# A change to a kernel

A Trainium2 kernel in raw Bass. Each change is traced through the code before it is run; then its result is given, and at the end why.

## The inputs

From the reference program:

~~~python
D_MODEL = 1024
BATCH = 1
SEQ = 256
DEPTH = 2
MEM_LEN = 256
CONV_CH = D_MODEL // 4
CONV_WIDTH = 31
CONV_PAD = (CONV_WIDTH - 1) // 2
DIFF_HEADS = 4
DIFF_W = D_MODEL // 2
DIFF_DV = DIFF_W // DIFF_HEADS
DIFF_DH = DIFF_DV // 2
DIFF_QK_W = DIFF_HEADS * 2 * DIFF_DH
MEM_HEADS = 4
MEM_W = D_MODEL // 4
MEM_DH = MEM_W // MEM_HEADS
MIX_W = CONV_CH + DIFF_W + MEM_W
IN_W = 2 * CONV_CH + 2 * DIFF_QK_W + DIFF_W + MEM_W
D_FF = 4 * D_MODEL
N_BUCKETS = 32
MAX_DISTANCE = 128
Q_BLOCK = 128
ALPHA = (2.0 * DEPTH) ** 0.25
BETA = (8.0 * DEPTH) ** -0.25
LN_EPS = 1e-5
DEPTH_2 = 1
CHUNK = 64
EPS = 1e-6
ATTN_HEADS = 16
HEAD_DIM = 64
Q_RANK = 256
KV_RANK = 128
IDX_HEADS = 16
IDX_DIM = 64
TOPK_MAX = 256
NUM_BUCKETS = 32
D_INNER = 2 * D_MODEL
SSD_HEADDIM = 64
SSD_HEADS = D_INNER // SSD_HEADDIM
SSD_GROUPS = 8
D_STATE = 128
CONV_W = 4
CONV_DIM = D_INNER + 2 * SSD_GROUPS * D_STATE
D_FF_2 = -(-8 * D_MODEL // (3 * 256)) * 256
IN_COLS = int(sum(IN_SIZES))
def setup_inputs(seed=0):
    out = dict(first_inputs(seed))
    for name, value in second_inputs(seed + 1).items():
        if name != "x":
            out[name + "_2"] = value
    return out
def setup_inputs(seed=0):
    import zlib
    import numpy as np
    out = dict(_drawn_inputs(seed))
    spreads = {}
    factors = {'conv_b': 7.12,
     'conv_ln_g': 8.0,
     'conv_ln_b': 8.0,
     'lambda_q1': 3.715,
     'lambda_k1': 3.048,
     'lambda_q2': 4.105,
     'lambda_k2': 4.213,
     'diff_norm_g': 8.0,
     'post_norm_mix_2': 3.797,
     'pre_norm_ffn_2': 2.833,
     'post_norm_ffn_2': 4.113,
     'q_norm_2': 5.859,
     'kv_norm_2': 8.0,
     'rel_bias_2': 4.253,
     'kidx_norm_2': 6.589,
     'conv_b_2': 8.0,
     'd_skip_2': 3.568,
     'ssd_norm_2': 4.002}
    for name, (base, spread) in spreads.items():
        noise = np.random.default_rng([zlib.crc32(name.encode()), seed]).standard_normal(out[name].shape)
        drawn = base * np.exp(spread * noise) if base else spread * noise
        out[name] = __import__('jax').numpy.asarray(drawn.astype(out[name].dtype))
    for name, factor in factors.items():
        out[name] = (out[name] * factor).astype(out[name].dtype)
    return out
~~~

## The kernel

This version passes the check below. Parts that the changes do not touch are left out, as marked.

~~~python
from contextlib import ExitStack
import numpy as np
import concourse.bass as bass
from concourse import mybir
ALU = mybir.AluOpType
ACT = mybir.ActivationFunctionType
F32 = mybir.dt.float32
I32 = mybir.dt.int32
X = mybir.AxisListType.X
P = 128
T = 256
TT = T // P
D = 1024
DC = D // P
DEPTH = 2
FF = 4 * D
FC = FF // P
TAPS = 31
PAD = TAPS // 2
ALPHA = (2.0 * DEPTH) ** 0.25
LN_EPS = 1e-5
RMS_EPS = 1e-6
RING = 3
ACCS = 4
UCOLS = 512
UROWS = 8
LAYER_UNITS = 30
ADA_AFTER = range(1, 7)
ADA_FIRST = 10
LAYER_ACCS = 44
ACT_STEPS = 4
DVE_STEPS = 150
STEPS = 12
DIFF_STEPS = 8
HEAD_ACCS = 16
LAYER_ROWS = {"b_in": (0, 18), "conv_b": (18, 2), "conv_ln_g": (20, 2), "conv_ln_b": (22, 2), "b_out": (24, 8),
              "ln1_g": (32, 8), "ln1_b": (40, 8), "ln2_g": (48, 8), "ln2_b": (56, 8), "diff_norm_g": (64, 1),
              "conv_w": (65, 62)}
SHARED_ROWS = {"emb_ln_g": (0, 8), "emb_ln_b": (8, 8), "ada_b_2": (16, 48), "pre_norm_mix_2": (64, 8),
               "post_norm_mix_2": (72, 8), "pre_norm_ffn_2": (80, 8), "post_norm_ffn_2": (88, 8),
               "q_norm_2": (96, 2), "kv_norm_2": (98, 1), "ssd_norm_2": (99, 16), "c_2": (115, 8)}
def layer_units():
    units = [("w_mem_kv", 0, 8, 0, 512)]
    units += [("w_in", 0, 8, c, min(UCOLS, 2304 - c)) for c in range(0, 2304, UCOLS)]
    units += [("w_out", 0, 8, c, UCOLS) for c in range(0, D, UCOLS)]
    for j in range(FF // UCOLS):
        units += [("w_up", 0, 8, j * UCOLS, UCOLS)]
        if j in ADA_AFTER:
            units += [("ada_w_2", 0, 8, (j - ADA_AFTER[0]) * UCOLS, UCOLS)]
    units += [("w_down", k, 8, c, UCOLS) for c in range(0, D, UCOLS) for k in range(0, FC, UROWS)]
    assert len(units) == LAYER_UNITS
    return units
TAPS2 = 4
HEADS2 = 16
SSD_HEADS = 32
SSD_GROUPS = 8
INNER = 2 * D
FF2 = 2816
FC2 = FF2 // P
TOPK = 64
STEPS2 = 16
KEPT = 384
FLOOR = -3.0e38
OUT = -1.0e30
COL_Z, COL_XBC, COL_DT, COL_GA, COL_GB = 464, 2512, 6608, 6640, 7664
def block_units():
    def cols(name, first, n, kn=8):
        return [[(name, 0, kn, c, UCOLS, 0)] for c in range(first, first + n, UCOLS)]
# ... lines 69 to 78 left out
BLOCK_UNITS = block_units()
def arrived(n):
    before = 16 * DEPTH * LAYER_UNITS // RING
    return before + 16 * sum(len(BLOCK_UNITS[m]) for m in range(n % RING, n + 1, RING))
class Steps:
    def __init__(self, engine, semaphore, per_layer):
        self.engine, self.semaphore, self.per_layer = engine, semaphore, per_layer
        self.layer, self.n = 0, 0
    def start(self, layer):
        self.layer, self.n = layer, 0
    def begin_layers(self, layer):
        self.before, self.layer, self.n = self.n, layer, self.n
    def end_layers(self):
        assert self.n - self.before == self.per_layer, (self.n - self.before, "linked steps of a layer")
        self.layer, self.n = DEPTH, self.before
    def mark(self, ins):
        self.n += 1
        ins.then_inc(self.semaphore, 1)
    def sync(self, back=0):
        self.engine.wait_ge(self.semaphore, self.layer * self.per_layer + self.n - back)
    def link(self, ins):
        self.mark(ins)
        self.sync()
def build(nc, a, out, stop=None):
    with ExitStack() as ctx:
        def sb(name, shape, dt=F32):
            return ctx.enter_context(nc.sbuf_tensor(name, shape, dt))
        def sem(name):
            return ctx.enter_context(nc.semaphore(name))
# ... lines 108 to 118 left out
        ysq = sb("ysq", [P, DC, T])
# ... lines 120 to 180 left out
        sgb, gtmp, ya, yb = mid[:, 0:8, :], mid[:, 8:12, :], mid[:, 16:24, :], mid[:, 8:16, :]
# ... lines 182 to 204 left out
        strips = nc.dram_tensor("strips", (4 * P * 2 * T + T,), F32).ap()
        acc = [ctx.enter_context(nc.psum_tensor(f"acc{i}", [P, 2, T], F32)) for i in range(ACCS)]
        scr = [ctx.enter_context(nc.psum_tensor(f"scr{i}", [P, 2, T], F32)) for i in range(2)]
        ptb = ctx.enter_context(nc.psum_tensor("ptb", [P, 4, P], F32))
        pvb = ctx.enter_context(nc.psum_tensor("pvb", [P, 2, P], F32))
# ... lines 210 to 241 left out
        cb_full, cb_free, ab_full, d_ready, dexp_ready, m_ready = map(sem, (
            "cb_full", "cb_free", "ab_full", "d_ready", "dexp_ready", "m_ready"))
        gate_used, ys_ready, zy_ready, zsq_ready, gy_ready, mix2_ready = map(sem, (
            "gate_used", "ys_ready", "zy_ready", "zsq_ready", "gy_ready", "mix2_ready"))
# ... lines 246 to 248 left out
        def rows_of(name, dram):
            return dram.rearrange("(r p) -> r p", p=P)
# ... lines 251 to 309 left out
        SMALL_DMAS = 2 * len(LAYER_ROWS) + len(SHARED_ROWS) + 4
        @block.scalar
        def _(act):
# ... lines 313 to 333 left out
            def full():
                act.wait_ge(filled, steps.layer * LAYER_ACCS + bank[0] + 1)
                bank[0] += 1
                return acc[(bank[0] - 1) % ACCS]
# ... lines 338 to 346 left out
            act.wait_ge(drained, ACCS + 2)
            act.activation(silc[:, 0, :], pcol[:, 2, 115:123], ACT.Exp, scale=-1.0).then_inc(silc_exp, 1)
            for h in range(4):
                b = full()
                act.activation(offs[:, h, :], b[:, :, :], ACT.Copy).then_inc(drained, 1)
            act.wait_ge(lam_in, 16 * 5)
            act.wait_ge(le_ready, 1)
            act.activation(le[:, 1, :, :], le[:, 0, :, :], ACT.Exp).then_inc(lam_exp, 1)
            act.wait_ge(xnorm, 1)
            steps.link(act.activation(rs0[:, :], mv[:, :, 1], ACT.Ln, bias=LN_EPS))
            act.activation(rs0[:, :], rs0[:, :], ACT.Exp, scale=-0.5).then_inc(xnorm_exp, 1)
            for j in range(4):
                b = full()
                for i in range(2):
                    c = 2 * j + i
                    ins = act.activation(x[:, c, :], b[:, i, :], ACT.Identity, scale=pcol[:, 2, c:c + 1],
                                         bias=pcol[:, 2, 8 + c:9 + c])
                    ins.then_inc(drained if i else x_ready, 1)
            def exponentials(i):
                act.wait_ge(nm_ready, l * STEPS + i + 1)
                for j in range(2):
                    ins = act.activation(pr[:, i % 2, j, :], lg[:, i % 2, j, :], ACT.Exp, bias=nm[:, i % 2, j:j + 1],
                                         accum_out=zz[:, i % 2, j:j + 1])
                ins.then_inc(exp_done, 1)
            def weights_back(i, n):
                act.wait_ge(t_full, l * STEPS + i + 1)
                act.activation(pt[:, i % 2, 0:n, :], ptb[:, 0:n, :], ACT.Copy).then_inc(pt_ready, 1)
            def output_back(i):
                act.wait_ge(o_full, l * STEPS + i + 1)
                h, t = i // 2, i % 2
                dst = mixed[:, 2 + h, t * P:(t + 1) * P]
                if i < DIFF_STEPS:
                    ins = act.activation(dst, pvb[:, 0, :], ACT.Identity, bias=lcol[:, 2 + h:3 + h])
                else:
                    ins = act.activation(dst, pvb[:, 0, :], ACT.Copy)
                ins.then_inc(o_drained, 1)
                if i < DIFF_STEPS and t == 1:
                    act.wait_ge(o_drained, l * STEPS + i + 2)
                    act.activation(osq, mixed[:, 2 + h, :], ACT.Square).then_inc(osq_ready, 1)
            def slot(k):
                if k < STEPS:
                    exponentials(k)
                if 0 <= k - 1 < STEPS:
                    weights_back(k - 1, 2 if k - 1 < DIFF_STEPS else 4)
                if 0 <= k - 2 < STEPS:
                    output_back(k - 2)
            def residual(first):
                pass
            def norm_out(g0, b0, count):
                for c in range(DC):
                    act.wait_ge(yn_ready, count + c // 2 + 1)
                    act.activation(x[:, c, :], y[:, c, :], ACT.Identity, scale=pc[:, g0 + c:g0 + c + 1],
                                   bias=pc[:, b0 + c:b0 + c + 1]).then_inc(x_ready, 1)
            def statistics(which):
                b = full()
                act.activation(st[:, :, :], b[:, :, :], ACT.Copy).then_inc(drained, 1)
                act.wait_ge(var_ready, 2 * l + which + 1)
                steps.link(act.activation(stw[:, 0, :], stw[:, 0, :], ACT.Ln, bias=LN_EPS))
                act.activation(stw[:, 1, :], stw[:, 0, :], ACT.Exp, scale=-0.5).then_inc(rstd_ready, 1)
            def squares(which, j):
                act.wait_ge(y_ready, 8 * l + 4 * which + j + 1)
                act.activation(ysq[:, 2 * j:2 * j + 2, :], y[:, 2 * j:2 * j + 2, :], ACT.Square).then_inc(sq_ready, 1)
            with act.Fori(0, DEPTH) as l:
                steps.begin_layers(l)
                bank[0] = 0
                def full():
                    act.wait_ge(filled, l * LAYER_ACCS + HEAD_ACCS + bank[0] + 1)
                    bank[0] += 1
                    return acc[(bank[0] - 1) % ACCS]
                def biased(dst, src, col):
                    return act.activation(dst, src, ACT.Identity, bias=pc[:, col:col + 1])
# ... lines 418 to 444 left out
                for k in range(STEPS + 2):
# ... lines 446 to 452 left out
                    elif k in (4, 6, 8, 10):
# ... lines 454 to 456 left out
                        act.wait_ge(drained, l * LAYER_ACCS + HEAD_ACCS + ACCS + bank[0])
                        act.activation(rst[:, h % 2, :], rst[:, h % 2, :], ACT.Exp, scale=-0.5).then_inc(rms_ready, 1)
                    if k == 5:
                        b = full()
# ... lines 461 to 464 left out
                    if k == 7:
                        b = full()
                        act.activation(cst[:, 1, :], b[:, 0, :], ACT.Ln, bias=LN_EPS).then_inc(drained, 1)
                        act.wait_ge(drained, l * LAYER_ACCS + HEAD_ACCS + ACCS + bank[0])
                        act.activation(cst[:, 1, :], cst[:, 1, :], ACT.Exp, scale=-0.5).then_inc(cstat, 1)
                    if k == 9:
                        act.wait_ge(cnorm, l + 1)
# ... lines 472 to 475 left out
                        steps.sync()
                        act.activation(ce, ca, ACT.Exp, scale=-1.0).then_inc(cexp, 1)
                for j in range(4):
                    b = full()
# ... lines 480 to 504 left out
            DONE = HEAD_ACCS + ACCS + DEPTH * LAYER_ACCS
            def copied(dst, src, func=ACT.Copy, **more):
                act.activation(dst, src, func, **more).then_inc(drained, 1)
            def own_drain():
                act.wait_ge(drained, DONE + bank[0])
            def inverse_rms(eps=RMS_EPS):
                b = full()
                copied(stw[:, 0, :], b[:, 0, :], ACT.Ln, bias=eps)
                own_drain()
                act.activation(stw[:, 1, :], stw[:, 0, :], ACT.Exp, scale=-0.5).then_inc(rstd_ready, 1)
            def modulated(first, gain, shift):
                for c in range(DC):
                    act.wait_ge(yn_ready, first + c // 2 + 1)
                    act.activation(y[:, c, :], y[:, c, :], ACT.Identity, scale=mcol[:, gain, c:c + 1],
                                   bias=mod2[:, shift + c:shift + c + 1]).then_inc(h2_ready, 1)
            act.wait_ge(x_ready, 4 + 16 * DEPTH)
            act.wait_ge(consts2_in, 16 * 8)
            act.activation(expa[:, :], per_head[:, 1, :], ACT.Exp).then_inc(dt_exp, 1)
            for j in range(4):
                act.activation(ysq[:, 2 * j:2 * j + 2, :], x[:, 2 * j:2 * j + 2, :], ACT.Square).then_inc(xsq_ready, 1)
            inverse_rms()
            modulated(8 * DEPTH, 0, 0)
            b = full()
            copied(ql, b[:, :, :])
            own_drain()
            act.activation(latsq[0], ql, ACT.Square).then_inc(lat_sq, 1)
            b = full()
            copied(kvki, b[:, :, :])
            own_drain()
            act.activation(latsq[1], kvki, ACT.Square).then_inc(lat_sq, 1)
            b = full()
            copied(widx[:, :, :], b[:, :, 0:16], scale=16 ** -0.5 * 64 ** -0.5)
            b = full()
            copied(coef[:, :], b[:, 0, 0:HEADS2])
            for i in range(2):
                b = full()
                n = 2 - i
                copied(latr[i], b[:, 0:n, :], ACT.Ln, bias=RMS_EPS)
                own_drain()
                act.activation(latr[i], latr[i], ACT.Exp, scale=-0.5).then_inc(lat_rstd, 1)
            for ci in range(8):
                for t in range(TT):
                    b = full()
                    dst = bias2[:, t, :, :].rearrange("p h (g s) -> p s g h", g=4)[:, 8 * ci:8 * ci + 8]
                    copied(dst, b[:, :, :].rearrange("p a b -> p (a b)").rearrange("p (s g h) -> p s g h", s=8, g=4))
            b = full()
            copied(kvtok[:, :, :], b[:, 0, :].rearrange("p (t c) -> p t c", t=TT))
            for j in range(8):
                copied(q2[:, 2 * j:2 * j + 2, :], full()[:, :, :])
            for j in range(4):
                copied(qi2[:, 2 * j:2 * j + 2, :], full()[:, :, :])
            def index_relu(i):
                act.wait_ge(i_full, i + 1)
                if i >= 4:
                    act.wait_ge(relu_used, i - 3)
                act.activation(relu2[:, i % 4], scr[i % 2][:, :, :], ACT.Relu).then_inc(relu_ready, 1)
            def output_back2(i):
                act.wait_ge(o_full, DEPTH * STEPS + i + 1)
                t, j = i // 8, i % 8
                act.activation(q2[:, 2 * j:2 * j + 2, t * P:(t + 1) * P], pvb[:, :, :], ACT.Copy).then_inc(o_drained, 1)
            def slot2(k):
                if k < STEPS2:
                    exponentials(k)
                if 0 <= k - 1 < STEPS2:
                    weights_back(k - 1, 4)
                if 0 <= k - 2 < STEPS2:
                    output_back2(k - 2)
            for b2 in range(16):
                b = full()
                if b2 >= 2:
                    act.wait_ge(pre_used, b2 - 1)
                copied(pre[:, b2 % 2, :, TAPS2 - 1:], b[:, :, :])
                if b2 < 4:
                    for i in range(4 * b2, 4 * b2 + 4):
                        index_relu(i)
                if 6 <= b2 < 15:
                    slot2(2 * b2 - 12)
                    slot2(2 * b2 - 11)
            b = full()
            copied(dtv[:, :, :], b[:, :, 0:SSD_HEADS])
            act.wait_ge(dt_sum, 1)
            steps.link(act.activation(dte[:, :, :], dte[:, :, :], ACT.Exp, scale=-1.0))
            act.activation(dte[:, :, :], dte[:, :, :], ACT.Ln, bias=1.0).then_inc(dt_log, 1)
            for q in (2, 3, 0, 1):
                act.wait_ge(pre_used, 4 * (q + 1))
                act.activation(xbc[:, 8 * q:8 * q + 8, :], xbc[:, 8 * q:8 * q + 8, :], ACT.Silu).then_inc(silu_done, 1)
            act.preload_act_table_set("natural_log_exp_and_others")
            for j in range(4):
                copied(ysq[:, 2 * j:2 * j + 2, :], full()[:, :, :])
            for j in range(4):
                copied(ya[:, 2 * j:2 * j + 2, :], full()[:, :, :])
                if j == 1:
                    copied(acum[:, :, :], full()[:, :, 0:SSD_HEADS])
                if j == 3:
                    copied(acumT, full()[0:SSD_HEADS, 0, :])
            for t in range(TT):
                for j in range(4):
                    copied(xtok2[:, t, 512 * j:512 * j + 512], full()[:, :, :].rearrange("p a b -> p (a b)"))
            for g in range(SSD_GROUPS):
                for u in range(2):
                    act.wait_ge(d_ready, 2 * g + u + 1)
                    act.activation(dec[:, 2 * u:2 * u + 2, :], dec[:, 2 * u:2 * u + 2, :], ACT.Exp).then_inc(dexp_ready, 1)
                b = full()
                if g < 4:
                    copied(sgb[:, 2 * g:2 * g + 2, :], b[:, :, :], ACT.Sigmoid)
                else:
                    j = g - 4
                    if j >= 2:
                        act.wait_ge(gate_used, j - 1)
                    copied(gtmp[:, 2 * (j % 2):2 * (j % 2) + 2, :], b[:, :, :], ACT.Sigmoid)
                copied(ys[:, 2 * g:2 * g + 2, :], full()[:, :, :])
            def z_square(j):
                act.wait_ge(zy_ready, j + 1)
                act.activation(hid[:, 2 * j:2 * j + 2, :], ys[:, 2 * j:2 * j + 2, :], ACT.Square).then_inc(zsq_ready, 1)
            for j in range(8):
                b = full()
                if j >= 2:
                    act.wait_ge(zy_ready, j - 1)
                else:
                    act.wait_ge(ys_ready, SSD_GROUPS)
                copied(ztmp[:, j % 2], b[:, :, :], ACT.Silu)
                if j >= 1:
                    z_square(j - 1)
            z_square(7)
            for j in range(4):
                if j == 2:
                    inverse_rms()
                copied(yb[:, 2 * j:2 * j + 2, :], full()[:, :, :])
            for j in range(4):
                copied(y[:, 2 * j:2 * j + 2, :], full()[:, :, :])
                own_drain()
                act.activation(hid[:, 2 * j:2 * j + 2, :], y[:, 2 * j:2 * j + 2, :], ACT.Square).then_inc(msq_ready, 1)
            inverse_rms()
            for j in range(4):
                act.wait_ge(xres_ready, 2 * j + 2)
                act.activation(hid[:, 8 + 2 * j:10 + 2 * j, :], x[:, 2 * j:2 * j + 2, :], ACT.Square).then_inc(xsq_ready, 1)
            inverse_rms()
            modulated(8 * DEPTH + 8, 1, 24)
            for j in range(FC2 // 2):
                b = full()
                if j >= 2:
                    act.wait_ge(hf_ready, j - 1)
                copied(ztmp[:, j % 2], b[:, :, :], ACT.Silu)
                copied(hid2[:, 2 * j:2 * j + 2, :], full()[:, :, :])
            for j in range(4):
                copied(y[:, 2 * j:2 * j + 2, :], full()[:, :, :])
                own_drain()
                act.activation(ysq[:, 2 * j:2 * j + 2, :], y[:, 2 * j:2 * j + 2, :], ACT.Square).then_inc(msq_ready, 1)
            inverse_rms()
            for t in range(TT):
                for j in range(2):
                    b = full()
# ... lines 657 to 659 left out
        def _(dve):
            steps = Steps(dve, dve_seq, DVE_STEPS)
            tt, ts, stt = dve.tensor_tensor, dve.tensor_scalar, dve.scalar_tensor_tensor
            dve.sem_inc(s_free, 2)
            steps.mark(dve.memset(upad[:, :, :], 0.0))
# ... lines 665 to 671 left out
            steps.sync()
            steps.mark(ts(thr[:, :], thr[:, :], lo[:, 0:1], None, ALU.subtract))
            steps.mark(ts(posq, posq, 6, None, ALU.arith_shift_right))
            steps.mark(ts(post[:, :], post[:, :], 6, None, ALU.arith_shift_right))
            steps.sync()
            steps.link(dve.tensor_copy(postf[:, :], post[:, :]))
            for t in range(TT):
                steps.mark(ts(adm[:, t, :], posq, postf[:, t:t + 1], None, ALU.is_le))
            for i in range(2):
                half = slice(64 * i, 64 * i + 64)
                steps.mark(dve.tensor_copy(dskip[half, :], per_head[half, 2, :].rearrange("p (c i) -> p c i", i=2)[:, :, i]))
            dve.memset(kz[64:128, 0, :, :], 0.0).then_inc(zeroed, 1)
# ... lines 684 to 687 left out
            steps.sync()
            dve.tensor_reduce(le[:, 0, :, :], lpr[:, :, :].rearrange("p i (l d) -> p i l d", l=DEPTH), X, ALU.add)\
               .then_inc(le_ready, 1)
            dve.wait_ge(lam_exp, 1)
            steps.link(tt(lam[:, :, 0], le[:, 1, 1, :], le[:, 1, 0, :], ALU.subtract))
            steps.link(tt(lam[:, :, 0], lam[:, :, 0], lam[:, :, 3], ALU.subtract))
            steps.link(ts(lam[:, :, 1], lam[:, :, 0], 1.0, None, ALU.add))
            dve.wait_ge(silc_exp, 1)
            steps.link(ts(silc[:, 0, :], silc[:, 0, :], 1.0, None, ALU.add))
            steps.link(dve.reciprocal(silc[:, 0, :], silc[:, 0, :]))
            steps.link(tt(silc[:, 1, :], silc[:, 0, :], pcol[:, 2, 115:123], ALU.mult))
            dve.wait_ge(x_in, 16)
# ... lines 700 to 707 left out
            for t in range(TT):
                ts(xtok[:, t, :], xtok[:, t, :], mv[:, t, 0:1], rs0[:, t:t + 1], ALU.subtract, ALU.mult).then_inc(xtok_ready, 1)
            def logits(i):
                dve.wait_ge(s_full, l * STEPS + i + 1)
                if i < DIFF_STEPS:
                    bias = bias1[:, i:i + 1, :].broadcast_to([P, 2, T])
                    ins = stt(lg[:, i % 2, :, :], scr[i % 2][:, :, :], 64 ** -0.5, bias, ALU.mult, ALU.add)
                else:
                    ins = ts(lg[:, i % 2, :, :], scr[i % 2][:, :, :], 64 ** -0.5, None, ALU.mult)
                ins.then_inc(s_free, 1)
                dve.wait_ge(s_free, l * STEPS + i + 3)
                dve.tensor_reduce(nm[:, i % 2, :], lg[:, i % 2, :, :], X, ALU.max, negate=True).then_inc(nm_ready, 1)
            def attention(i, diff=False):
                dve.wait_ge(exp_done, l * STEPS + i + 1)
                s = i % 2
                steps.link(dve.reciprocal(rz[:, s, :], zz[:, s, :]))
                if diff:
                    steps.link(tt(rz[:, s, 1:2], rz[:, s, 1:2], lc[:, 0:1], ALU.mult))
                    steps.link(ts(at[:, s, 0, :], pr[:, s, 0, :], rz[:, s, 0:1], None, ALU.mult))
                    stt(at[:, s, 0, :], pr[:, s, 1, :], rz[:, s, 1:2], at[:, s, 0, :], ALU.mult, ALU.add)\
                        .then_inc(at_ready, 1)
# ... lines 729 to 732 left out
            def over(ap, n):
                return ap.unsqueeze(1).broadcast_to([P, n, T])
            def residual(j, value, count):
                dve.wait_ge(drained, value)
                pair = slice(2 * j, 2 * j + 2)
                stt(y[:, pair, :], x[:, pair, :], ALPHA, y[:, pair, :], ALU.mult, ALU.add).then_inc(y_ready, 1)
            def normalise(which, drained_value):
                dve.wait_ge(drained, drained_value)
                steps.link(tt(stw[:, 0, :], st[:, 0, :], st[:, 0, :], ALU.mult))
                tt(stw[:, 0, :], st[:, 1, :], stw[:, 0, :], ALU.subtract).then_inc(var_ready, 1)
                for j in range(4):
                    pair = slice(2 * j, 2 * j + 2)
                    steps.mark(tt(y[:, pair, :], y[:, pair, :], over(st[:, 0, :], 2), ALU.subtract))
                dve.wait_ge(rstd_ready, 2 * l + which + 1)
                for j in range(4):
                    pair = slice(2 * j, 2 * j + 2)
                    steps.sync(3 - j)
                    tt(y[:, pair, :], y[:, pair, :], over(stw[:, 1, :], 2), ALU.mult).then_inc(yn_ready, 1)
            dve.wait_ge(bias_in, 16 * 8)
            with dve.Fori(0, DEPTH) as l:
# ... lines 753 to 761 left out
                steps.sync()
                ts(lcol[:, 6:7], pc[:, 64:65], lc[:, 2:3], None, ALU.mult).then_inc(cur_ready, 1)
                dve.wait_ge(drained, done + 4)
                steps.link(ts(ce, ce, 1.0, None, ALU.add))
# ... lines 766 to 817 left out
            DONE = HEAD_ACCS + ACCS + DEPTH * LAYER_ACCS
            def bank_out(n):
                dve.wait_ge(drained, DONE + n)
            def times_rstd(dst, src, count):
                dve.wait_ge(rstd_ready, 2 * DEPTH + count)
                for j in range(4):
                    pair = slice(2 * j, 2 * j + 2)
                    tt(dst[:, pair, :], src[:, pair, :], over(stw[:, 1, :], 2), ALU.mult).then_inc(yn_ready, 1)
            dve.wait_ge(ada_back, DEPTH)
            steps.link(tt(mod2[:, :], mod[:, :, :].rearrange("p l c -> p (l c)"), pcol[:, 2, 16:64], ALU.add))
            steps.mark(stt(mcol[:, 0, :], mod2[:, 8:16], 1.0, pcol[:, 2, 64:72], ALU.add, ALU.mult))
            steps.mark(stt(mcol[:, 1, :], mod2[:, 32:40], 1.0, pcol[:, 2, 80:88], ALU.add, ALU.mult))
            steps.mark(tt(mcol[:, 2, :], mod2[:, 16:24], pcol[:, 2, 72:80], ALU.mult))
            steps.mark(tt(mcol[:, 3, :], mod2[:, 40:48], pcol[:, 2, 88:96], ALU.mult))
            steps.sync()
            times_rstd(y, x, 1)
            def bias_steps(ci):
                if ci >= 2:
                    dve.wait_ge(filled, HEAD_ACCS + DEPTH * LAYER_ACCS + 7 + 2 * (ci - 1))
                tt(steps_of[ci % 2], over(posqf[:, :], 8), thr[:, 8 * ci:8 * ci + 8].unsqueeze(2).broadcast_to([P, 8, T]),
                   ALU.is_le).then_inc(step_ready, 1)
            bank_out(2)
            bias_steps(0)
            bank_out(5)
            tt(blk[:, :, :], groups[:, :, :], coef[:, :].unsqueeze(1).broadcast_to([P, 4, HEADS2]), ALU.mult)\
                .then_inc(blk_ready, 1)
# ... lines 844 to 850 left out
            for i in range(2):
                half = slice(64 * i, 64 * i + 64)
                stt(kiz[half, i, :], kvki[half, 1, :], pcol[half, 4, 32:33], latr[1][half, 0, :], ALU.mult, ALU.mult)\
                    .then_inc(lat_ready, 1)
            for ci in range(2, 8):
                bias_steps(ci)
            def conv2(b2):
                bank_out(37 + b2)
                for i in range(2):
                    c = 2 * b2 + i
                    steps.mark(ts(xbc[:, c, :], pre[:, b2 % 2, i, 0:T], pcol[:, 3, c:c + 1], pcol[:, 4, c:c + 1], ALU.mult, ALU.add))
                for tap in range(1, TAPS2):
                    for i in range(2):
                        c = 2 * b2 + i
                        steps.sync(1)
                        ins = stt(xbc[:, c, :], pre[:, b2 % 2, i, tap:tap + T], pcol[:, 3, 32 * tap + c:32 * tap + c + 1],
                                  xbc[:, c, :], ALU.mult, ALU.add)
                        if tap == TAPS2 - 1 and i == 1:
                            ins.then_inc(pre_used, 1)
                        else:
                            steps.mark(ins)
            def index_scores(i):
                t, j = i // 8, i % 8
                dve.wait_ge(relu_ready, i + 1)
                for m in range(2):
                    h = 2 * j + m
                    w = widx[:, t, h:h + 1]
                    if h == 0:
                        ins = ts(isc[:, t, :], relu2[:, i % 4, m, :], w, None, ALU.mult)
                    else:
                        steps.sync()
                        ins = stt(isc[:, t, :], relu2[:, i % 4, m, :], w, isc[:, t, :], ALU.mult, ALU.add)
                    if m == 0:
                        steps.mark(ins)
                    else:
                        ins.then_inc(relu_used, 1)
                        dve.wait_ge(relu_used, i + 1)
            def select(t):
                steps.link(tt(isc[:, t, :], isc[:, t, :], adm[:, t, :], ALU.mult))
                steps.link(ts(adm[:, t, :], adm[:, t, :], 1.0, -FLOOR, ALU.subtract, ALU.mult))
                steps.link(tt(isc[:, t, :], isc[:, t, :], adm[:, t, :], ALU.add))
                src = isc
                for r in range(TOPK // 8):
                    steps.link(dve.max(top[:, t, :], src[:, t, :]))
                    steps.link(dve.match_replace(out=iwork[:, t, :], in_to_replace=top[:, t, :], in_values=src[:, t, :],
                                                 imm_value=FLOOR))
                    src = iwork
                steps.link(tt(adm[:, t, :], isc[:, t, :], iwork[:, t, :], ALU.is_equal))
                steps.link(ts(adm[:, t, :], adm[:, t, :], OUT, None, ALU.mult))
            def logits2(i):
                t, j = i // 8, i % 8
                dve.wait_ge(s_full, DEPTH * STEPS + i + 1)
                stt(lg[:, i % 2, :, :], scr[i % 2][:, :, :], P ** -0.5, bias2[:, t, 2 * j:2 * j + 2, :], ALU.mult, ALU.add)\
                    .then_inc(s_free, 1)
                dve.wait_ge(s_free, DEPTH * STEPS + i + 3)
                steps.link(tt(lg[:, i % 2, :, :], lg[:, i % 2, :, :], over(adm[:, t, :], 2), ALU.add))
                dve.tensor_reduce(nm[:, i % 2, :], lg[:, i % 2, :, :], X, ALU.max, negate=True).then_inc(nm_ready, 1)
            for b2 in range(16):
                conv2(b2)
                if b2 < 4:
                    for i in range(4 * b2, 4 * b2 + 4):
                        index_scores(i)
                if b2 in (4, 5):
                    select(b2 - 4)
                if 6 <= b2 < 15:
                    for k in (2 * b2 - 12, 2 * b2 - 11):
                        if k < STEPS2:
                            logits2(k)
                        if 0 <= k - 1 < STEPS2:
                            attention(k - 1)
            bank_out(53)
            dtb = per_head[:, 0:1, :].broadcast_to([P, TT, SSD_HEADS])
            steps.link(tt(dtv[:, :, :], dtv[:, :, :], dtb, ALU.add))
            stt(dte[:, :, :], dtv[:, :, :], -1.0, dtv[:, :, :], ALU.mult, ALU.max).then_inc(dt_sum, 1)
            dve.wait_ge(dt_log, 1)
            steps.link(stt(dtp[:, :, :], dtv[:, :, :], 0.0, dte[:, :, :], ALU.max, ALU.add))
            dve.wait_ge(dt_exp, 1)
            stt(da[:, :, :], dtp[:, :, :], -1.0, expa[:, :].unsqueeze(1).broadcast_to([P, TT, SSD_HEADS]), ALU.mult, ALU.mult)\
                .then_inc(da_ready, 1)
            bank_out(60)
            for g in range(SSD_GROUPS):
                dve.wait_ge(cb_full, g + 1)
                tt(cbm[:, g % 2, :], ptb[:, :, :].rearrange("p a b -> p (a b)")[:, 0:KEPT], tri[:, :], ALU.mult).then_inc(cb_free, 1)
                for u in range(2):
                    dve.wait_ge(ab_full, 2 * g + u + 1)
                    for m in range(2):
                        h = 4 * g + 2 * u + m
                        ts(dec[:, 2 * u + m, 0:T], scr[u][:, m, :], acum[:, 0, h:h + 1], 0.0, ALU.subtract, ALU.min)
                        ins = ts(dec[:, 2 * u + m, T:KEPT], scr[u][:, m, P:T], acum[:, 1, h:h + 1], 0.0, ALU.subtract, ALU.min)
                    ins.then_inc(d_ready, 1)
                dve.wait_ge(cb_free, g + 1)
                for u in range(2):
                    dve.wait_ge(dexp_ready, 2 * g + u + 1)
                    for m in range(2):
                        q = 2 * u + m
                        h = 4 * g + q
                        stt(mat[:, g % 2, q, 0:T], dec[:, q, 0:T], dtp[:, 0, h:h + 1], cbm[:, g % 2, 0:T], ALU.mult, ALU.mult)
                        ins = stt(mat[:, g % 2, q, T:KEPT], dec[:, q, T:KEPT], dtp[:, 1, h:h + 1], cbm[:, g % 2, T:KEPT],
                                  ALU.mult, ALU.mult)
                    ins.then_inc(m_ready, 1)
                if g >= 4:
                    j = g - 4
                    bank_out(71 + 2 * g + 1)
                    pair = slice(2 * j, 2 * j + 2)
                    tt(ya[:, pair, :], ya[:, pair, :], gtmp[:, 2 * (j % 2):2 * (j % 2) + 2, :], ALU.mult).then_inc(gate_used, 1)
                bank_out(71 + 2 * g + 2)
                for i in range(2):
                    c = 2 * g + i
                    ins = stt(ys[:, c, :], xbc[:, c, :], dskip[:, c:c + 1], ys[:, c, :], ALU.mult, ALU.add)
                    if i == 0:
                        steps.mark(ins)
                ins.then_inc(ys_ready, 1)
            steps.sync()
            dve.wait_ge(ys_ready, SSD_GROUPS)
            def gained(j):
                dve.wait_ge(zsq_ready, j + 1)
                for i in range(2):
                    c = 2 * j + i
                    ts(ys[:, c, :], ys[:, c, :], pcol[:, 2, 99 + c:100 + c], None, ALU.mult).then_inc(gy_ready, 1)
            for j in range(8):
                bank_out(88 + j)
                tt(ys[:, 2 * j:2 * j + 2, :], ys[:, 2 * j:2 * j + 2, :], ztmp[:, j % 2], ALU.mult).then_inc(zy_ready, 1)
                if j >= 1:
                    gained(j - 1)
            gained(7)
            dve.wait_ge(rstd_ready, 2 * DEPTH + 2)
            for j in range(4):
                pair = slice(2 * j, 2 * j + 2)
                steps.mark(tt(sgb[:, pair, :], sgb[:, pair, :], over(stw[:, 1, :], 2), ALU.mult))
            steps.sync()
            dve.wait_ge(gate_used, 4)
            for j in range(4):
                pair = slice(2 * j, 2 * j + 2)
                bank_out(96 + j if j < 2 else 97 + j)
                steps.link(tt(yb[:, pair, :], yb[:, pair, :], sgb[:, pair, :], ALU.mult))
                tt(ysq[:, pair, :], ya[:, pair, :], yb[:, pair, :], ALU.add).then_inc(mix2_ready, 1)
            def add_normalised(count, yn, gain, dst, done_sem):
                bank_out(count)
                times_rstd(y, y, yn)
                for c in range(DC):
                    dve.wait_ge(yn_ready, 8 * DEPTH + 4 * (yn - 2) + c // 2 + 1)
                    stt(dst[:, c, :], y[:, c, :], mcol[:, gain, c:c + 1], x[:, c, :], ALU.mult, ALU.add).then_inc(done_sem, 1)
            add_normalised(105, 3, 2, x, xres_ready)
            dve.wait_ge(xres_ready, DC)
            times_rstd(y, x, 4)
            for j in range(FC2 // 2):
                bank_out(108 + 2 * j)
                pair = slice(2 * j, 2 * j + 2)
                tt(hid2[:, pair, :], hid2[:, pair, :], ztmp[:, j % 2], ALU.mult).then_inc(hf_ready, 1)
            add_normalised(132, 5, 3, y, fin_ready)
        @block.tensor
        def _(pe):
# ... lines 1003 to 1005 left out
            def mm(dst, w, m, start, stop):
                ins = pe.matmul(dst, w, m, start=start, stop=stop, skip_group_check=True)
                if to_release[0] and not stop:
                    to_release[0] -= 1
                    ins.then_inc(used, 1)
                return ins
            def head_bank():
                b = acc[bank[0] % ACCS]
                pe.wait_ge(drained, bank[0] + 1)
                bank[0] += 1
                return b
# ... lines 1017 to 1046 left out
            def scores(i):
                pe.wait_ge(s_free, l * STEPS + i + 1)
                h, t = i // 2, i % 2
                q = qT[:, h] if i < DIFF_STEPS else qmT[:, h - 4]
                for j in range(2):
                    ins = pe.matmul(scr[i % 2][:, j, :], q[:, t * P:(t + 1) * P], kz[:, j, h, :], start=True, stop=True)
                ins.then_inc(s_full, 1)
            def transposes(i, pairs):
                pe.wait_ge(at_ready, l * STEPS + i + 1)
                pe.wait_ge(pt_ready, l * STEPS + i + 1)
                for j in range(pairs):
                    for kt in range(TT):
                        ins = pe.transpose(ptb[:, 2 * j + kt, :], at[:, i % 2, j, kt * P:(kt + 1) * P], ident[:, :])
                ins.then_inc(t_full, 1)
# ... lines 1061 to 1076 left out
            def slot(k):
                if k < STEPS:
                    scores(k)
                if 0 <= k - 1 < STEPS:
                    transposes(k - 1, 1 if k - 1 < DIFF_STEPS else 2)
                if 0 <= k - 2 < STEPS:
                    values(k - 2)
            with pe.Fori(0, DEPTH) as l:
# ... lines 1085 to 1087 left out
                def free_bank():
                    pe.wait_ge(drained, done + bank[0] + 1)
                    bank[0] += 1
                    return acc[(bank[0] - 1) % ACCS]
                def ready(n):
                    pe.wait_ge(drained, done + ACCS + n)
                def next_unit():
                    n = units_done[0]
                    pe.wait_ge(loaded[n % RING], 16 * (LAYER_UNITS // RING * l + n // RING + 1))
                    units_done[0] += 1
                    return ring[:, n % RING]
                def features(w, tiles, moving):
                    for j in range(0, len(tiles), 2):
                        b = free_bank()
                        for i, c in enumerate(tiles[j:j + 2]):
                            for k in range(DC):
                                ins = mm(b[:, i, :], w[:, k, c * P:(c + 1) * P], moving[:, k, :], k == 0, k == DC - 1)
                        ins.then_inc(filled, 1)
# ... lines 1106 to 1174 left out
                def statistics(which):
                    b = free_bank()
                    for c in range(DC):
                        pe.wait_ge(sq_ready, 8 * l + 4 * which + c // 2 + 1)
                        mm(b[:, 0, :], ones[:, 0, :], y[:, c, :], c == 0, False)
                        ins = mm(b[:, 1, :], ones[:, 0, :], ysq[:, c, :], False, c == DC - 1)
                    ins.then_inc(filled, 1)
# ... lines 1182 to 1219 left out
            def next_unit():
                n = units_done[0]
                pe.wait_ge(loaded[n % RING], arrived(n))
                units_done[0] += 1
                return ring[:, n % RING]
            def mean_squares(semaphore, first, per, src, chunks, which=0, col=0, b=None, last=True):
                if b is None:
                    b = free_bank()
                for c in range(chunks):
                    if semaphore is not None:
                        pe.wait_ge(semaphore, first + c // per + 1)
                    ins = mm(b[:, col, :], ones[:, which, :], src[:, c, :], c == 0, c == chunks - 1)
                if last:
                    ins.then_inc(filled, 1)
                return b
# ... lines 1235 to 1256 left out
            pe.wait_ge(lat_sq, 2)
            mean_squares(None, 0, 1, latsq[1], 1, which=2, col=1, b=b)
            mean_squares(None, 0, 1, latsq[1][:, 1:2, :], 1, which=2)
            pe.wait_ge(blk_ready, 1)
            for ci in range(8):
# ... lines 1262 to 1284 left out
            def index_scores(i):
                t, j = i // 8, i % 8
                if i == 0:
                    pe.wait_ge(s_free, DEPTH * STEPS + 2)
                    ready(36)
                if i >= 2:
                    pe.wait_ge(relu_ready, i - 1)
                for m in range(2):
                    ins = pe.matmul(scr[i % 2][:, m, :], qi2[:, j, t * P:(t + 1) * P], kiz[:, m, :], start=True, stop=True)
                ins.then_inc(i_full, 1)
            def scores2(i):
                t, j = i // 8, i % 8
                pe.wait_ge(s_free, DEPTH * STEPS + i + 1)
                if i < 2:
                    pe.wait_ge(relu_ready, 16)
                for m in range(2):
                    ins = pe.matmul(scr[i % 2][:, m, :], q2[:, 2 * j + m, t * P:(t + 1) * P], kvn[:, :], start=True, stop=True)
                ins.then_inc(s_full, 1)
            def values2(i):
                pe.wait_ge(pt_ready, DEPTH * STEPS + i + 2)
                pe.wait_ge(o_drained, DEPTH * STEPS + i + 1)
                for m in range(2):
                    for kt in range(TT):
                        ins = pe.matmul(pvb[:, m, :], kvtok[:, kt, :], pt[:, i % 2, 2 * m + kt, :], start=kt == 0, stop=kt == 1)
                ins.then_inc(o_full, 1)
# ... lines 1310 to 1326 left out
            w = next_unit()
            b = free_bank()
            for t in range(TT):
                for k in range(DC):
                    ins = mm(b[:, t, 0:SSD_HEADS], y[:, k, t * P:(t + 1) * P], w[:, k, 0:SSD_HEADS], k == 0, k == DC - 1)
            ins.then_inc(filled, 1)
            to_release[0] += 1
            w = next_unit().rearrange("p k n -> p (k n)")
            pe.wait_ge(o_drained, DEPTH * STEPS + STEPS2 + 1)
            for j in range(4):
                b = free_bank()
                for h in range(4 * j, 4 * j + 4):
                    half = 64 * (h % 2)
                    ins = mm(b[half:half + 64, h // 2 % 2, :], w[:, 64 * h:64 * h + 64], q2[:, h, :], True, True)
                ins.then_inc(filled, 1)
            to_release[0] += 1
            ready(57)
            for u in range(2):
                w = next_unit()
                for j in range(2):
                    features(w, [2 * j, 2 * j + 1], ysq)
                to_release[0] += 1
                if u == 0:
                    pe.wait_ge(da_ready, 1)
                    b = free_bank()
                    mm(b[:, 0, 0:SSD_HEADS], tri[:, 0:P], da[:, 0, :], True, True)
                    mm(b[:, 1, 0:SSD_HEADS], tri[:, P:T], da[:, 0, :], True, False)
                    mm(b[:, 1, 0:SSD_HEADS], tri[:, 0:P], da[:, 1, :], False, True).then_inc(filled, 1)
                else:
                    ready(60)
                    b = free_bank()
                    for t in range(TT):
                        ins = pe.transpose(b[0:SSD_HEADS, 0, t * P:(t + 1) * P], acum[:, t, :], ident[:, :])
                    ins.then_inc(filled, 1)
            pe.wait_ge(silu_done, 4)
            for t in range(TT):
                for j in range(4):
                    b = free_bank()
                    flat = b[:, :, :].rearrange("p a b -> p (a b)")
                    for i in range(4):
                        ins = pe.transpose(flat[:, i * P:(i + 1) * P], xbc[:, 4 * j + i, t * P:(t + 1) * P], ident[:, :])
                    ins.then_inc(filled, 1)
            ready(63)
            for g in range(SSD_GROUPS):
                if g >= 1:
                    pe.wait_ge(cb_free, g)
                flat = ptb[:, :, :].rearrange("p a b -> p (a b)")
                mm(flat[:, 0:T], xbc[:, 16 + g, 0:P], xbc[:, 24 + g, :], True, True)
                mm(flat[:, T:KEPT], xbc[:, 16 + g, P:T], xbc[:, 24 + g, P:T], True, True).then_inc(cb_full, 1)
                for u in range(2):
                    if g >= 1:
                        pe.wait_ge(d_ready, 2 * (g - 1) + u + 1)
                    for m in range(2):
                        h = 4 * g + 2 * u + m
                        ins = mm(scr[u][:, m, :], ident[0:SSD_HEADS, h:h + 1].broadcast_to([SSD_HEADS, P]), acumT, True, True)
                    ins.then_inc(ab_full, 1)
                if g % 2 == 0:
                    w = next_unit()
                features(w, [2 * (g % 2), 2 * (g % 2) + 1], y)
                if g % 2:
                    to_release[0] += 1
                pe.wait_ge(m_ready, 2 * g + 2)
                if g == 0:
                    ready(71)
                b = free_bank()
                for q in range(4):
                    h = 4 * g + q
                    half = slice(64 * (q % 2), 64 * (q % 2) + 64)
                    mm(b[half, q // 2, :], xtok2[:, 0, 64 * h:64 * h + 64], mat[:, g % 2, q, 0:T], True, False)
                    ins = mm(b[half, q // 2, P:T], xtok2[:, 1, 64 * h:64 * h + 64], mat[:, g % 2, q, T:KEPT], False, True)
                ins.then_inc(filled, 1)
            for u in range(4):
                features(next_unit(), [0, 1, 2, 3], y)
                to_release[0] += 1
            def long_product(src, chunks, per_unit, semaphore, per):
                bs = [free_bank() for _ in range(2)]
                for k0 in range(0, chunks, per_unit):
                    w = next_unit()
                    for k in range(min(per_unit, chunks - k0)):
                        kk = k0 + k
                        pe.wait_ge(semaphore, kk // per + 1)
                        for j in range(4):
                            ins = mm(bs[j // 2][:, j % 2, :], w[:, k, j * P:(j + 1) * P], src[:, kk, :],
                                     kk == 0 and j % 2 == 0, kk == chunks - 1)
                            if kk == chunks - 1 and j % 2:
                                ins.then_inc(filled, 1)
                    to_release[0] += 1
            long_product(ys, 16, 8, gy_ready, 1)
            mean_squares(zsq_ready, 0, 2, hid, 2 * DC, which=3)
            long_product(ys, 16, 8, gy_ready, 1)
            pe.wait_ge(mix2_ready, 4)
            for u in range(2):
                features(next_unit(), [0, 1, 2, 3], ysq)
                to_release[0] += 1
            mean_squares(msq_ready, 0, 2, hid, DC)
            mean_squares(xsq_ready, 4, 2, hid[:, 8:16, :], DC)
            pe.wait_ge(h2_ready, 2 * DC)
            for j in range(FC2 // 2):
                w = next_unit()
                features(w, [0, 1, 2, 3], y)
                to_release[0] += 1
            for half in range(2):
                long_product(hid2, FC2, 8, hf_ready, 2)
            mean_squares(msq_ready, 4, 2, ysq, DC)
# ... lines 1431 to 1439 left out
def constants():
# ... lines 1441 to 1445 left out
    bucket = (rel > 0) * half + np.where(n < exact, n, np.minimum(large, half - 1))
    onehot = (bucket[None, :] == np.arange(32)[:, None]).astype(np.float32)
    ones = np.empty((P, 4, P), np.float32)
    ones[:, 0], ones[:, 1], ones[:, 2], ones[:, 3] = 1 / D, 1 / 256, 1 / P, 1 / INNER
# ... lines 1450 to 1462 left out
    for i, c in enumerate(changes):
        lo[i + 1] = r2[c]
        diff[b2[c], i + 1] += 1
        diff[b2[c - 1], i + 1] -= 1
    key, query = np.arange(P)[:, None], np.arange(T)[None, :]
    tri = np.concatenate([query >= key, query[:, :P] >= key], 1).astype(np.float32)
    group = np.arange(P)[:, None, None] // 32 == np.arange(4)[None, :, None]
    return {"k_tri": tri, "k_lo": np.tile(lo, 4)[:, None].copy(), "k_diff": np.tile(diff, (1, 4)),
            "k_groups": np.broadcast_to(group, (P, 4, HEADS2)).astype(np.float32), "k_ident": np.eye(P, dtype=np.float32), "k_ones": ones, "k_onehot": onehot, "k_lam": lam}
def kernel(**inputs):
# ... lines 1473 to 1476 left out
    for name, value in list(inputs.items()) + list(constants().items()):
        value = np.ascontiguousarray(value)
        arrays[f"in_{name}"] = value
        a[name] = nc.dram_tensor(f"in_{name}", value.shape, mybir.dt.from_np(value.dtype), kind="ExternalInput").ap()
    out = nc.dram_tensor("out_0", (1, T, D), F32, kind="ExternalOutput").ap()
# ... lines 1482 to 1485 left out
~~~

## The check

Each version is built for the chip and then run in the instruction-level simulator with its race detector on. The run must end, and the outputs must be finite and agree with the reference within bounds. A version can fail by a data race, a semaphore race, a deadlock, NaN or inf, wrong values, a read of memory that it has not written, or a refusal by the build. The simulator fills memory that was never written with NaN and refuses most reads of bytes that still belong to an earlier tile.

## Change 1, to the kernel above

~~~diff
--- before.py
+++ after.py
@@ -600,18 +600,22 @@
             for t in range(TT):
                 for j in range(4):
                     copied(xtok2[:, t, 512 * j:512 * j + 512], full()[:, :, :].rearrange("p a b -> p (a b)"))
-            for g in range(SSD_GROUPS):
+            def decays(g):
                 for u in range(2):
                     act.wait_ge(d_ready, 2 * g + u + 1)
                     act.activation(dec[:, 2 * u:2 * u + 2, :], dec[:, 2 * u:2 * u + 2, :], ACT.Exp).then_inc(dexp_ready, 1)
+            decays(0)
+            for g in range(SSD_GROUPS):
                 b = full()
                 if g < 4:
-                    copied(sgb[:, 2 * g:2 * g + 2, :], b[:, :, :], ACT.Sigmoid)
+                    copied(sgb[:, 2 * g:2 * g + 2, :], b[:, :, :], ACT.Exp, scale=-1.0)
                 else:
                     j = g - 4
                     if j >= 2:
                         act.wait_ge(gate_used, j - 1)
-                    copied(gtmp[:, 2 * (j % 2):2 * (j % 2) + 2, :], b[:, :, :], ACT.Sigmoid)
+                    copied(gtmp[:, 2 * (j % 2):2 * (j % 2) + 2, :], b[:, :, :], ACT.Exp, scale=-1.0)
+                if g + 1 < SSD_GROUPS:
+                    decays(g + 1)
                 copied(ys[:, 2 * g:2 * g + 2, :], full()[:, :, :])
             def z_square(j):
                 act.wait_ge(zy_ready, j + 1)
@@ -928,7 +932,7 @@
             stt(da[:, :, :], dtp[:, :, :], -1.0, expa[:, :].unsqueeze(1).broadcast_to([P, TT, SSD_HEADS]), ALU.mult, ALU.mult)\
                 .then_inc(da_ready, 1)
             bank_out(60)
-            for g in range(SSD_GROUPS):
+            def differences(g):
                 dve.wait_ge(cb_full, g + 1)
                 tt(cbm[:, g % 2, :], ptb[:, :, :].rearrange("p a b -> p (a b)")[:, 0:KEPT], tri[:, :], ALU.mult).then_inc(cb_free, 1)
                 for u in range(2):
@@ -938,6 +942,7 @@
                         ts(dec[:, 2 * u + m, 0:T], scr[u][:, m, :], acum[:, 0, h:h + 1], 0.0, ALU.subtract, ALU.min)
                         ins = ts(dec[:, 2 * u + m, T:KEPT], scr[u][:, m, P:T], acum[:, 1, h:h + 1], 0.0, ALU.subtract, ALU.min)
                     ins.then_inc(d_ready, 1)
+            def matrices(g):
                 dve.wait_ge(cb_free, g + 1)
                 for u in range(2):
                     dve.wait_ge(dexp_ready, 2 * g + u + 1)
@@ -948,11 +953,21 @@
                         ins = stt(mat[:, g % 2, q, T:KEPT], dec[:, q, T:KEPT], dtp[:, 1, h:h + 1], cbm[:, g % 2, T:KEPT],
                                   ALU.mult, ALU.mult)
                     ins.then_inc(m_ready, 1)
+            differences(0)
+            matrices(0)
+            for g in range(SSD_GROUPS):
+                if g + 1 < SSD_GROUPS:
+                    dve.wait_ge(m_ready, 2 * g + 2)
+                    differences(g + 1)
+                bank_out(71 + 2 * g + 1)
+                gate = sgb[:, 2 * g:2 * g + 2, :] if g < 4 else gtmp[:, 2 * (g % 2):2 * (g % 2) + 2, :]
+                steps.link(ts(gate, gate, 1.0, None, ALU.add))
+                steps.link(dve.reciprocal(gate, gate))
                 if g >= 4:
-                    j = g - 4
-                    bank_out(71 + 2 * g + 1)
-                    pair = slice(2 * j, 2 * j + 2)
-                    tt(ya[:, pair, :], ya[:, pair, :], gtmp[:, 2 * (j % 2):2 * (j % 2) + 2, :], ALU.mult).then_inc(gate_used, 1)
+                    pair = slice(2 * (g - 4), 2 * (g - 4) + 2)
+                    tt(ya[:, pair, :], ya[:, pair, :], gate, ALU.mult).then_inc(gate_used, 1)
+                if g + 1 < SSD_GROUPS:
+                    matrices(g + 1)
                 bank_out(71 + 2 * g + 2)
                 for i in range(2):
                     c = 2 * g + i
@@ -1366,8 +1381,7 @@
                     for i in range(4):
                         ins = pe.transpose(flat[:, i * P:(i + 1) * P], xbc[:, 4 * j + i, t * P:(t + 1) * P], ident[:, :])
                     ins.then_inc(filled, 1)
-            ready(63)
-            for g in range(SSD_GROUPS):
+            def decay_products(g):
                 if g >= 1:
                     pe.wait_ge(cb_free, g)
                 flat = ptb[:, :, :].rearrange("p a b -> p (a b)")
@@ -1380,11 +1394,16 @@
                         h = 4 * g + 2 * u + m
                         ins = mm(scr[u][:, m, :], ident[0:SSD_HEADS, h:h + 1].broadcast_to([SSD_HEADS, P]), acumT, True, True)
                     ins.then_inc(ab_full, 1)
+            ready(63)
+            decay_products(0)
+            for g in range(SSD_GROUPS):
                 if g % 2 == 0:
                     w = next_unit()
                 features(w, [2 * (g % 2), 2 * (g % 2) + 1], y)
                 if g % 2:
                     to_release[0] += 1
+                if g + 1 < SSD_GROUPS:
+                    decay_products(g + 1)
                 pe.wait_ge(m_ready, 2 * g + 2)
                 if g == 0:
                     ready(71)
~~~

### Trace

1. The hunks in order.
- ACT loop over g: a helper `decays(g)` holds the two `dec` exponentials. `decays(0)` is hoisted, and `decays(g + 1)` sits between the gate copy and the `ys` copy. Gates become `ACT.Exp, scale=-1.0` into `sgb` or `gtmp`. Semaphores are d_ready, dexp_ready, filled, drained, gate_used.
- DVE: `differences(g)` (ptb, scr, cbm, dec; cb_full, cb_free, ab_full, d_ready) is split from `matrices(g)` (dec, cbm, mat; cb_free, dexp_ready, m_ready).
- DVE loop: a wait on m_ready, `differences(g + 1)`, `bank_out(72 + 2g)`, add 1, reciprocal, the `ya` product for g >= 4, `matrices(g + 1)`, then the `ys` part.
- PE: `decay_products(g)` holds the ptb and scr products. Number 0 is hoisted after `ready(63)`, and number g+1 goes after `features` of g.

2. Is the drained numbering intact? ACT still increments drained exactly twice per g. The gate copy gives 71+2g+1 and the `ys` copy gives 71+2g+2; `decays` increments only dexp_ready. PE fills the gate bank in `features` (two tiles, one bank) and then the product bank, so `full()` and `free_bank()` rotate in the same order. For g=0 the values are 72 and 73, for g=4 80 and 81, for g=7 86 and 87. The later `bank_out(88 + j)` matches.

3. Can the start deadlock? PE runs `decay_products(0)` with no wait, then features 0. Its `decay_products(1)` waits for cb_free 1 and d_ready 1 and 2, all from `differences(0)`. DVE `matrices(0)` waits for cb_free 1 and dexp_ready 1, 2, which ACT gives in `decays(0)` before it needs any bank. DVE at g=0 waits for m_ready 2 (its own), then cb_full 2 and ab_full 3, 4. PE gives these before it waits for m_ready. ACT copies gate 0 (72) before `decays(1)`, which waits for d_ready 3, 4. DVE then passes 72, and `matrices(1)` gets dexp_ready 3, 4. PE passes m_ready 2 and `ready(71)`, since the xtok2 copies precede `decays(0)`, and fills product 0. ACT drains it as 73 and DVE goes on. No cycle appears.

4. Middle trip, g=4. PE: features 4, then `decay_products(5)` with cb_free 5 and d_ready 9, 10, made by `differences(4)` in DVE trip 3. It then waits for m_ready 10, made by `matrices(4)` in trip 3. DVE trip 4: m_ready 10, `differences(5)`, bank 80, add, reciprocal, gate_used 1, then `matrices(5)` needing dexp_ready 11, 12. ACT trip 4: j=0, no gate_used wait, gate drained as 80, `decays(5)` on d_ready 11, 12, then `ys` 81. Each waited value lies earlier on its producer.

5. Does the gate_used wait close a loop at the end? ACT g=6 waits for gate_used 1, which DVE gives in trip 4 before `matrices(5)`. ACT g=7 waits for gate_used 2, given in trip 5 after bank 82. ACT made that at its own g=5. In trip 7 DVE skips both helpers, waits for 86, gives gate_used 4 and waits for 87. PE trip 7 has no `decay_products` and waits for m_ready 16, from `matrices(7)` in trip 6. It closes.

6. Is `dec` overwritten while still read? `differences(g + 1)` writes all four slices. ACT's exponentials for g ended before dexp_ready 2g+2, which `matrices(g)` waited for. The reads by `matrices(g)` are covered by the added `dve.wait_ge(m_ready, 2 * g + 2)`. Only the last instruction of each u increments; the Trainium skill's PSUM page calls the VectorE queue strict FIFO and says engine-attached updates fire on completion. That the reads of earlier instructions have ended when the last completes agrees with this.

7. `cbm` and `mat` have two slots. `differences(g + 1)` writes cbm slot (g+1)%2, last read by `matrices(g-1)`, whose m_ready 2g is below the awaited 2g+2. Slot g%2 still holds group g, already consumed. `matrices(g + 1)` waits for cb_free g+2 before reading the new cbm. For mat, slot (g+1)%2 was last read by PE product g-1. The old code had passed bank_out(71+2g+2); the new one only 71+2g+1. Is that enough? Product g-1 was drained as 71+2g, which is lower, and its drain waited for `filled` on the last matmul of the product. At g=1, `matrices(2)` writes slot 0 after 74, and product 0 was drained as 73. This is enough.

8. PSUM: `decay_products(g + 1)` rewrites ptb after cb_free g+1, the increment on the DVE read of ptb for g. It rewrites scr[u] after d_ready 2g+u+1, on the last of four reads of scr[u]. DVE reads again only after cb_full g+2 and ab_full. Each tensor is a bank: acc 4, scr 2, ptb, pvb make 8. The products are single matmuls with start and stop True into disjoint columns, so a cleared written-bit has no later accumulation to spoil. In acc, the product bank is opened after `decay_products` and not interleaved.

9. Ring releases: `mm` increments `used` only where `not stop`. Every call in `decay_products` passes stop True, so a pending release after odd g still lands on the first y product, as before. That comes after the features that read the unit. The helper neither takes a unit nor rebinds `w`. Each helper that uses `ins` also assigns its own before using it.

10. Gate arithmetic: ACT writes exp(-v); DVE adds 1 and takes the reciprocal, giving the sigmoid. `steps.link` on both makes the add visible to the reciprocal and the reciprocal to the `ya` product. Slot for g >= 4: `gtmp[:, 2 * (g % 2)...]` equals ACT's `j % 2` with j=g-4, since 4 is even. For g < 4, `sgb` gets all eight chunks finished before the later product with `stw`. Nothing is inverted twice and no gate is missed.

11. Is `gtmp` reused too early? ACT j=2 waits for gate_used 1, attached to the `ya` product, which follows add and reciprocal. `yb = mid[:, 8:16, :]` overlaps `gtmp`; ACT writes it after the z loop, where it waits for ys_ready 8 and zy_ready, on DVE instructions after the last gate. `ya` is mid 16 to 24, disjoint.

12. Could exp(-v) become inf? That needs v below about -88. The projections come from normalised `y`; nothing printed makes them that large. Even inf would give 1/inf = 0, though an inf on the way might count. The skill's 400 ulp budget for exp is small next to fp32 tolerances on a sigmoid. Both operands are SBUF fp32, legal on DVE.

13. Step numbers: the added links run after the layer loop, so the DVE_STEPS assertion is not touched. `steps.sync` waits for the full count, including the pending `ys` mark of the trip before. The mark on i=0 of `ys` is still followed by the final `steps.sync()`, and i=1 by the wait on ys_ready.

14. Aliases of dec, mat and cbm lie in omitted lines. Slot 0 of mat and all of dec are first written at the same place as before; slot 1 of mat now after 72 rather than 73. The only work between is product 0, which reads xtok2 and mat slot 0.

15. Weighing: no cycle, no uncovered reuse and no count slip was found. The riskiest new access is the write of `mat` by `matrices(g + 1)` ahead of product g's drain, closed by `bank_out(71 + 2 * g + 1)`, which already includes the drain of product g-1. Small remaining risks are overflow of the exponential and hidden aliases. The forecast is a pass.

Verdict before the run: it passes the check (chance of passing: 91 in 100).

### Result

The version passed the check.

## Why change 1 passed

A near version failed with a data race:

~~~text
RaceCondition: Single-core race (core 0)
WRITE(ysq) without proper synchronization with prior op READ(ysq) which is DVE instruction #814, but this WRITE is only synchronized with DVE instructions through #813.
Prior Instruction I-3155 : DVE TensorScalarPtr wait:S[dexp_ready]>=1 out=[dt.float32@work_set:[[3584, 128], [1, 256]]] in=[dt.float32@ysq_set:[[2048, 128], [1, 256]], dt.float32@dtp_set:[[64, 128], [1, 1]], dt.float32@mid_set+3072:[[6144, 128], [1, 256]]] op0=AluOpType.mult reverse0=False op1=AluOpType.mult reverse1=False apply_transpose=False is_tensor_scalar_addr=False is_scalar_tensor_tensor=True is_tensor_tensor_scan=False negate_second_output=False 
[cut]
~~~

From that version to this one:

~~~diff
--- before.py
+++ after.py
@@ -958,6 +958,5 @@
             for g in range(SSD_GROUPS):
                 if g + 1 < SSD_GROUPS:
-                    if g >= 1:
-                        dve.wait_ge(m_ready, 2 * g + 2)
+                    dve.wait_ge(m_ready, 2 * g + 2)
                     differences(g + 1)
                 bank_out(71 + 2 * g + 1)
~~~

The easiest place to break is the reuse of `dec`. The change puts `differences(g + 1)`, which writes all four `dec` slices, behind `matrices(g)`, which reads them, on the same engine.

In the passing kernel, `bank_out(71 + 2 * g + 2)` stood between them. That drain follows a PE product which had waited for `m_ready` 2g+2. Now that drain wait comes after both helpers. The direct `dve.wait_ge(m_ready, 2 * g + 2)` replaces it.

The near version skipped this wait at g=0 only. Its message names as prior read a DVE instruction with `wait:S[dexp_ready]>=1`, inputs in `ysq_set`, `dtp_set` and `mid_set`: the first `stt` of `matrices(0)`, reading `dec[:, 0, 0:T]`, whose bytes lie in `ysq_set`. The unsynchronised write is likely the first `ts` into `dec` in `differences(1)`; the message is cut before naming it. The waits left there, `cb_full` 2 and `ab_full` 3, lead back through PE to `cb_free` and `d_ready`. Both are raised before that read, which fits "only synchronized with DVE instructions through #813".

The deciding rule fits the message: even on one engine such as DVE, a compute instruction's write over bytes an earlier compute instruction reads needs a semaphore path that covers that read or an explicit drain between the two. What the near version would do on a chip is not run.

The trace in hindsight. The forecast was right. Step 6 decided it: "covered by the added `dve.wait_ge(m_ready, 2 * g + 2)`" is the one wait whose absence at g=0 made the near version race. Step 15 ranked the `mat` write as riskiest, while the near run points at `dec`; step 7's closing of `mat` recounts correctly (product g-1 drained as 71+2g).

Step 14 is false: "The only work between is product 0". Between drained 72 and 73 ACT also runs `decays(1)`, writing `dec`, and the copy into `ys`. Its view of the aliases rested on left-out lines; the message shows `dec` in `ysq_set` and `cbm` in `mid_set`.

The pass settles, for these inputs in the simulator, the overflow doubt of step 12 and the alias doubt of step 14.

To carry over. When a loop is pipelined so that the next group's writes move ahead of a drain wait, find which buffer reads that drain had indirectly covered, and check that a wait or an explicit drain that covers them, such as a direct wait on the reader's own semaphore, stands before the writes in every trip, the first included.
